# A change to a kernel

A Trainium2 kernel in raw Bass. Each change is traced through the code before it is run; then its result is given, and at the end why.

## The inputs

From the reference program:

~~~python
D_MODEL = 1024
BATCH = 1
SEQ = 256
DEPTH = 1
CHUNK = 64
GLA_HEADS = 4
GLA_DK = 64
GLA_DV = 128
GLA_GATE_RANK = 16
GLA_TAU = 16.0
ATT_HEADS = 8
ATT_DH = 64
IDX_HEADS = 8
IDX_DH = 32
TOPK_MAX = 256
Q_BLOCK = CHUNK
REL_BUCKETS = 32
REL_MAX_DIST = 128
N_GROUPS = 4
EXPERTS_PER_GROUP = 8
N_EXPERTS = N_GROUPS * EXPERTS_PER_GROUP
EXPERT_TOPK = 2
D_EXPERT = 128
EPS = 1e-6
GLA_QK_W = GLA_HEADS * GLA_DK
GLA_V_W = GLA_HEADS * GLA_DV
ATT_W = ATT_HEADS * ATT_DH
IDX_Q_W = IDX_HEADS * IDX_DH
SPLITS = (GLA_QK_W, GLA_QK_W, GLA_V_W, GLA_V_W, GLA_GATE_RANK, ATT_W, ATT_W, ATT_W, IDX_Q_W, IDX_DH, IDX_HEADS, D_MODEL, D_MODEL)
D_IN = 2 * GLA_QK_W + 2 * GLA_V_W + GLA_GATE_RANK + 3 * ATT_W + IDX_Q_W + IDX_DH + IDX_HEADS + 2 * D_MODEL
HEAD_DIM = 64
N_HEADS_FOX = 8
N_HEADS_DIL = 8
D_FOX = N_HEADS_FOX * HEAD_DIM
D_DIL = N_HEADS_DIL * HEAD_DIM
D_MIX = D_FOX + D_DIL
D_PROJ = 3 * D_FOX + 3 * D_DIL + N_HEADS_FOX
BLOCK = 128
ROPE_THETA = 10000.0
NEG = -1e30
def setup_inputs(seed=0):
    out = dict(first_inputs(seed))
    for name, value in second_inputs(seed + 1).items():
        if name != "x":
            out[name + "_2"] = value
    return out
def setup_inputs(seed=0):
    import zlib
    import numpy as np
    out = dict(_drawn_inputs(seed))
    spreads = {}
    factors = {'g_gla': 3.052,
     'g_q': 8.0,
     'g_k': 4.145,
     'b_re': 8.0,
     'q_norm_fox_2': 4.034,
     'q_norm_dil_2': 3.678,
     'k_norm_dil_2': 3.412,
     'out_norm_fox_2': 10.774,
     'out_norm_dil_2': 11.099,
     'b_router_group_2': 15.439,
     'b_router_expert_2': 27.009,
     'norm_ffn_2': 5.396}
    for name, (base, spread) in spreads.items():
        noise = np.random.default_rng([zlib.crc32(name.encode()), seed]).standard_normal(out[name].shape)
        drawn = base * np.exp(spread * noise) if base else spread * noise
        out[name] = jnp.asarray(drawn.astype(out[name].dtype))
    for name, factor in factors.items():
        out[name] = (out[name] * factor).astype(out[name].dtype)
    return out
~~~

## The kernel

This version passes the check below. Parts that the changes do not touch are left out, as marked.

~~~python
from contextlib import ExitStack
import numpy as np
import concourse.bass as bass
from concourse import mybir
F32 = mybir.dt.float32
I32 = mybir.dt.int32
ALU = mybir.AluOpType
ACT = mybir.ActivationFunctionType
AX = mybir.AxisListType
P = 128
T, D = 256, 1024
TT = T // P
# ... lines 13 to 20 left out
NE, NG, EPG = 32, 4, 8
NR_COLS = NG + NE
F1, F2 = 128, 512
EPS = 1e-6
NEG = -1e30
PICKED = -3e38
NEVER = 3e38
SLOTS = 32
NOWHERE = 4 * T
EG = 4
NGRP = NE // EG
RING = 6
SLOT = 4096
QA, KA, VA, RA, AL, QB, KB, VB, QI, KI, WI, GA, GB = (
    0, 256, 512, 1024, 1536, 1552, 2064, 2576, 3088, 3344, 3376, 3384, 4408)
R_MIX, R_FFN, R_MIX2, R_FFN2, R_OFOX, R_ODIL, R_GLA, R_GQ, R_GK, R_FQ, R_FK = (
    0, 8, 16, 24, 32, 36, 40, 41, 42, 43, 44)
NROWS = 45
C_ID, C_AFTER, C_BEFORE, C_ONES, C_UPTO, C_IOTA, C_CHUNK, C_COS, C_SIN, C_TOK, C_FOLD, C_ADM = (
# ... lines 40 to 45 left out
def shape_constants():
    c = np.zeros((P, NCONST1), np.float32)
    i, j = np.arange(P)[:, None], np.arange(P)[None, :]
    c[:, C_ID:C_ID + P] = i == j
    c[:, C_AFTER:C_AFTER + P] = (i > j) & (i // CHUNK == j // CHUNK)
# ... lines 51 to 57 stand in the diff
    inv = (1.0 / np.power(np.float32(10000.0), np.arange(0, DH, 2, dtype=np.float32) / np.float32(DH))).astype(np.float32)
    t, s = np.arange(T)[:, None], np.arange(T)[None, :]
    ang = np.arange(T, dtype=np.float32)[:, None] * inv[None, :]
    def tiles(a):
        return a.reshape(TT, P, -1).transpose(1, 0, 2).reshape(P, -1)
    c[:, C_COS:C_COS + TT * 32] = tiles(np.cos(ang))
    c[:, C_SIN:C_SIN + TT * 32] = tiles(np.sin(ang))
    c[:, C_ADM:C_ADM + TT * T] = tiles(np.where(s < (t // CHUNK + 1) * CHUNK, 0.0, NEG))
    c2 = np.zeros((P, NCONST2), np.float32)
# ... lines 67 to 82 left out
def program(nc, a, out):
    with ExitStack() as ctx:
# ... lines 85 to 90 left out
        x_sb = xx[:, 0:TT * D].rearrange("p (t d) -> p t d", t=TT)
        xnT = xx[:, TT * D:SLOT].rearrange("p (k t) -> p k t", k=KD)
# ... lines 93 to 96 left out
        b_route = sb("b_route", [P, 2, NR_COLS])
# ... lines 98 to 101 left out
        posm = sb("posm", [P, TT, NE + 2 * EG])
# ... lines 103 to 167 left out
        junk = kb3(12, TT, D)
        lg = kb(20, TT * NR_COLS).rearrange("p (t n) -> p t n", t=TT)
        sel = kb(21, TT * NE).rearrange("p (t n) -> p t n", t=TT)
        route_g = kb(22, TT * 2 * 16).rearrange("p (t i n) -> p t i n", t=TT, i=2)
        route_e = kb(23, TT * 2 * 40).rearrange("p (t i n) -> p t i n", t=TT, i=2)
        route_m = kb(24, TT * 2 * 8).rearrange("p (t i n) -> p t i n", t=TT, i=2)
        route_t = kb(25, TT * NG).rearrange("p (t n) -> p t n", t=TT)
        rows = kb(72, P)
        ps = ctx.enter_context(nc.psum_tensor("ps", [P, 8 * 512], F32))
        def bank(b, n=512, o=0):
            return ps[:, b * 512 + o:b * 512 + o + n]
# ... lines 179 to 205 left out
        s_sq = sem("norm_sums")
        s_ms = sem("means")
        s_rt = sem("roots")
        s_xs = sem("norm_scaled")
        s_rs = sem("norm_factors")
        s_ntp = sem("norm_transposed")
        s_nev_a = sem("norm_evacuated_by_act")
# ... lines 213 to 255 left out
        s_fo = sem("forget_product_out")
# ... lines 257 to 265 left out
        s_xn = sem("residual_added")
# ... lines 267 to 274 left out
        s_rl = sem("router_logits")
        s_rexp_in = sem("router_exp_in")
        s_rexp = sem("router_exp")
        s_sel = sem("routed")
        s_cnt = sem("expert_counts")
        s_pos = sem("route_positions")
# ... lines 281 to 306 left out
        ident = const[:, C_ID:C_ID + P]
        ones = const[:, C_ONES:C_ONES + P]
# ... lines 309 to 343 left out
        def _(sp):
            sp.dma_start(const[:, C_ID:C_ID + P], a["shape_const"][:, C_ID:C_ID + P]).then_inc(s_id, 16)
            for tt in range(TT):
                sp.dma_start(x_sb[:, tt, :], a["x"][0][tt * P:(tt + 1) * P, :]).then_inc((s_x, s_x1)[tt], 16)
# ... lines 348 to 436 left out
            sp.wait_ge(s_pos, 2)
# ... lines 438 to 448 left out
                sp.reg_load(rounds[1], nround[0:1, 1:2])
                sp.reg_mov(first[1], 0)
            for n in range(2):
# ... lines 452 to 459 stand in the diff
        x_rstd = stat[:, 174:176]
        m8 = stat[:, 112:120]
        m16 = stat[:, 112:128].rearrange("p (t n) -> p t n", t=TT)
# ... lines 463 to 496 left out
        for b, (wg, we, bg, be) in enumerate((("w_rg", "w_re", "b_rg", "b_re"),
# ... lines 498 to 508 left out
            SMALL.append((b_route[:, b, 0:NG], a[bg][0].partition_broadcast(P)))
            SMALL.append((b_route[:, b, NG:], eb.partition_broadcast(P)))
        SMALL.append((w_fa[:, :, 0:AH], a["w_in_2"][0][:, 6 * 512:].rearrange("(p k) n -> p k n", p=P)))
        SMALL.append((b_fa[:, :], a["b_forget_2"][0].partition_broadcast(P)))
        SMALL.append((g_dil[:, 0, :], a["q_norm_dil_2"][0].partition_broadcast(P)))
        SMALL.append((g_dil[:, 1, :], a["k_norm_dil_2"][0].partition_broadcast(P)))
        N_SMALL = 16 * len(SMALL)
        NTP0 = (0, 4, 12, 16)
# ... lines 517 to 522 stand in the diff
            elif m % 2 == 1:
                eng.wait_ge(s_xn, 2 * (m - 1) + 2 * tt + 2)
            else:
                eng.wait_ge(s_fin_a, tt + 1)
                eng.wait_ge(s_fin_d, tt + 1)
        @block.gpsimd
        def _(pool):
# ... lines 530 to 539 left out
            for tt in range(TT):
                nk = P * (tt + 1)
                pool.wait_ge(s_mask, tt + 1)
                pool.tensor_tensor(bm[tt], bm[tt], pick_mask[:, tt:tt + 1, 0:nk].broadcast_to([P, AH, nk]),
                                   ALU.add).then_inc(s_bm, 1)
# ... lines 545 to 598 left out
        def _(act):
            act.dma_start(gcol[:, 0:KD], a["g_mix"][0].rearrange("(p k) -> p k", p=P)).then_inc(s_gain, 16)
            def root(n):
                act.wait_ge(s_ms, n)
                act.activation(st_r, st_a, ACT.Sqrt).then_inc(s_rt, 1)
            def warm_root(i):
                act.activation(warm[:, 1 + i:2 + i], warm[:, 0:1], ACT.Sqrt)
            def out_sums(i, tt, normalised):
                act.wait_ge(s_on, normalised)
                act.activation(junk_o[i][:, tt, :], o_tm[i][:, tt, :], ACT.Square,
                               accum_out=st_a[:, 2 * i + tt:2 * i + tt + 1]).then_inc(s_osq, 1)
# ... lines 610 to 614 left out
            def both_attentions():
                for i in range(8 + 1):
                    if i < 8:
                        tt, m = PAIRS[i]
                        nk = NKV[tt]
                        for e in range(2):
# ... lines 621 to 623 left out
                            act.activation(p, p, ACT.Exp, scale=-1.0, bias=negmax[:, c:c + 1],
                                           accum_out=rsum[:, c:c + 1]).then_inc(s_fex, 1)
                    if i >= 1:
# ... lines 627 to 631 left out
                        act.activation(two(f_probT[w % 2], nw), two(bank(0), nw), ACT.Copy).then_inc(s_fpT, 1)
                    if i < 8:
                        for e in range(2):
# ... lines 635 to 637 left out
                            act.activation(p, p, ACT.Exp, scale=-1.0, bias=d_negmax[:, c:c + 1],
                                           accum_out=d_rsum[:, c:c + 1]).then_inc(s_dex, 1)
# ... lines 640 to 642 left out
            def norm(m, row):
# ... lines 644 to 648 left out
                def squares():
                    for tt in range(TT):
                        x_ready(act, m, tt)
                        act.activation((junk if m == 0 else junk2)[:, tt, :], x_sb[:, tt, :], ACT.Square,
                                       accum_out=st_a[:, tt:tt + 1]).then_inc(s_sq, 1)
                if m == 0:
                    squares()
                    root(ROOTS["x0"])
                act.wait_ge(s_gain, 16)
                for k in (4, 5, 6, 7) if m == 0 else (0, 1, 4, 5):
                    act.wait_ge(s_ntp, NTP0[m] + k // 2 + 1)
                    act.activation((x_T if m == 0 else xnT)[:, k, :], bank(norm_bank(m) + k // 2, T, (k % 2) * T), ACT.Copy,
                                   scale=gcol[:, row + k:row + k + 1]).then_inc(s_nev_a, 1)
                if m > 0:
                    squares()
                    root(ROOTS[f"x{m}"])
# ... lines 665 to 679 stand in the diff
                if m == 1:
                    for tt in range(TT):
                        act.wait_ge(s_xs, 3 + tt)
                        act.dma_start(xs_dram[tt * P:(tt + 1) * P, :], xs[:, tt, :]).then_inc(s_xd, 16)
            def sparse_attention():
                for i in range(8 + 1):
                    if i < 8:
                        tt, m = PAIRS[i]
                        nk = NKV[tt]
                        for e in range(2):
# ... lines 690 to 692 left out
                            act.activation(p, p, ACT.Exp, scale=-1.0, bias=negmax[:, c:c + 1],
                                           accum_out=rsum[:, c:c + 1]).then_inc(s_ex, 1)
                    if i >= 1:
# ... lines 696 to 699 left out
                        act.activation(two(probT, nw), two(bank(2 * (i % 2)), nw), ACT.Copy).then_inc(s_pT, 1)
            def moe(b):
# ... lines 702 to 706 left out
                def group(n, half):
# ... lines 708 to 710 left out
                    act.activation(pick_T[half], bank(5, T), ACT.Copy).then_inc(s_pkT[0], 1)
                    act.wait_ge(s_ht[0], n1)
                    act.activation(hid[:, 0, :], bank(4, P), ACT.Copy).then_inc(s_hid[0], 1)
                    act.wait_ge(s_y[0], n1)
                    act.activation(y_sb[:, 0:512], bank(4), ACT.Copy).then_inc(s_ysb_a[0], 1)
                def group2(n):
                    for j in range(EG):
                        u1 = act.snap(n * EG + (j + 1))
                        gate(u1, j)
                        if j == 0:
                            act.wait_ge(s_ptp[1], act.snap(n + 1))
                            act.wait_ge(s_scat, act.snap(n * EG + 2))
                            act.activation(pick_T2[:, 0:2 * T], bank(4), ACT.Copy).then_inc(s_pkT[1], 1)
# ... lines 724 to 732 left out
                if b == 0:
                    for tt in range(TT):
                        act.wait_ge(s_last, 2 * tt + 1)
                        act.activation(x_sb[:, tt, 0:512], bank(2 * tt), ACT.Copy).then_inc(s_fin_a, 1)
                else:
                    for n in range(2):
                        act.wait_ge(s_last, 5 + 2 * n)
                        act.activation(x_quarter(2 * n), bank_quarter(2 * n), ACT.Copy).then_inc(s_fin_a, 1)
# ... lines 741 to 745 left out
            act.activation(q_tm[:, 0, :], bank(2), ACT.Copy, scale=x_rstd[:, 0:1]).then_inc(s_pev_a, 1)
# ... lines 747 to 751 left out
            act.activation(idx_tm[:, 0, 384:400], bank(6, GRANK, 296), ACT.Copy).then_inc(s_itm, 1)
            act.wait_ge(s_itp, 1)
            act.activation(qiT, tiles4(6, 2), ACT.Copy).then_inc(s_pev_a, 1)
            for n, dst in ((CH_KB, k_tm), (CH_VB, v_tm)):
                act.wait_ge(s_proj, n + 1)
                act.activation(dst[:, 0, :], bank(2 * (n % 2)), ACT.Copy).then_inc(s_pev_a, 1)
# ... lines 758 to 766 left out
            act.activation(qaT, tiles4(0, 2), ACT.Copy, scale=GDK ** -0.5).then_inc(s_pev_a, 1)
# ... lines 768 to 774 left out
            act.dma_start(scratch.rearrange("h (c i) n -> (h c) i n", i=AH),
                          rel_row[:, :].unsqueeze(1).broadcast_to([P, AH, 512])).then_inc(s_rel_dram, 16)
            act.wait_ge(s_proj, CH_VA + 1)
            act.activation(va[:, 0, :], bank(2), ACT.Copy).then_inc(s_pev_a, 1)
# ... lines 779 to 784 left out
            for n in range(3):
# ... lines 786 to 788 left out
                if n == 0:
                    act.wait_ge(s_go, 1)
                    for i in range(2):
                        act.activation(og.rearrange("p t (n i e) -> p t n i e", n=2, i=2)[:, :, :, i],
                                       bank(6 + i).rearrange("p (t n e) -> p t n e", t=TT, n=2),
                                       ACT.Copy).then_inc(s_gog, 1)
                    root(ROOTS["gla"])
                if n == 1:
                    act.wait_ge(s_gtp, 1)
                    act.activation(gla_T, tiles4(4), ACT.Copy, scale=gcol[:, R_GLA:R_GLA + 1]).then_inc(s_gT, 1)
            act.wait_ge(s_mask, 2)
            act.wait_ge(s_htp, 1)
            act.activation(qT, tiles4(4), ACT.Copy, scale=gcol[:, R_GQ:R_GQ + 1]).then_inc(s_hT_a, 1)
            sparse_attention()
            act.wait_ge(s_otp, 1)
            act.activation(att_T, tiles4(4), ACT.Copy).then_inc(s_oT, 1)
# ... lines 805 to 807 left out
            act.wait_ge(s_rexp_in, 1)
            act.activation(lg, lg, ACT.Exp).then_inc(s_rexp, 1)
            moe(0)
# ... lines 811 to 817 stand in the diff
                if n == 0:
                    act.wait_ge(s_fz, 2)
                    act.activation(f_l, f_z, ACT.Abs).then_inc(s_fe, 1)
# ... lines 821 to 824 left out
                if n == 1:
                    act.wait_ge(s_fc, 1)
                    act.wait_ge(s_clr, 64)
                    for p0, e in ((96, 0), (32, 1)):
                        act.activation(aug_l2[p0:p0 + AH, e],
                                       bank(4, T)[p0:p0 + AH].unsqueeze(1).broadcast_to([AH, AH // 2, T]),
                                       ACT.Copy).then_inc(s_aug, 1)
# ... lines 832 to 841 left out
            act.activation(q2T, tiles4(4), ACT.Copy).then_inc(s_hT_a, 1)
            act.wait_ge(s_proj, CH_BG + 6)
            act.activation(v2_tm[:, 0, :], bank(2), ACT.Copy, scale=x_rstd[:, 0:1]).then_inc(s_pev_a, 1)
# ... lines 845 to 856 left out
            act.activation(lg, lg, ACT.Exp).then_inc(s_rexp, 1)
            moe(1)
        @block.vector
        def _(dve):
            done = [0]
            def step(ins):
                done[0] += 1
                ins.then_inc(s_dve, 1)
                dve.wait_ge(s_dve, done[0])
            def note(ins):
                done[0] += 1
                ins.then_inc(s_dve, 1)
            def rstd(name, n, width):
                dve.tensor_scalar(st_a, st_a, 4.0 / width, 4 * EPS, ALU.mult, ALU.add).then_inc(s_ms, 1)
                dve.wait_ge(s_rt, ROOTS[name])
                dve.wait_ge(s_ms, ROOTS[name])
                step(dve.reciprocal(st_y, st_r))
                step(dve.tensor_tensor(st_z, st_a, st_y, ALU.mult))
                step(dve.scalar_tensor_tensor(out=st_z, in0=st_z, scalar=-1.0, in1=st_y, op0=ALU.mult, op1=ALU.mult))
                step(dve.scalar_tensor_tensor(out=st_y, in0=st_z, scalar=3.0, in1=st_y, op0=ALU.add, op1=ALU.mult))
            def norm(m, row):
                if m == 0:
                    dve.wait_ge(s_gain, 16)
                    for k in range(4):
                        dve.wait_ge(s_ntp, k // 2 + 1)
                        dve.tensor_scalar(x_T[:, k, :], bank(norm_bank(0) + k // 2, T, (k % 2) * T),
                                          gcol[:, row + k:row + k + 1], None, ALU.mult).then_inc(s_nev_d, 1)
                    dve.wait_ge(s_sq, 2)
# ... lines 885 to 889 left out
                    dve.tensor_copy(x_rstd, st_y[:, 0:TT]).then_inc(s_diag, 1)
# ... lines 891 to 893 left out
                    for k in (0, 4):
                        dve.tensor_tensor(xnT[:, k:k + 4, :], x_T[:, k:k + 4, :],
                                          bank(5, T).unsqueeze(1).broadcast_to([P, 4, T]), ALU.mult).then_inc(s_xs, 1)
# ... lines 897 to 900 left out
                for k in (2, 3, 6, 7):
                    dve.wait_ge(s_ntp, NTP0[m] + k // 2 + 1)
                    dve.tensor_scalar(xnT[:, k, :], bank(norm_bank(m) + k // 2, T, (k % 2) * T), gcol[:, row + k:row + k + 1], None,
                                      ALU.mult).then_inc(s_nev_d, 1)
                if m > 0:
# ... lines 906 to 924 stand in the diff
                rstd(name, g, n)
                xv = x.rearrange("p (g n) -> p g n", n=n)
                return dve.tensor_tensor(xv, xv, st_y[:, 0:g].unsqueeze(2).broadcast_to([P, g, n]), ALU.mult)
            def sparse_attention(beside):
                for i in range(8):
# ... lines 930 to 934 left out
                    for e in range(2):
                        c = 8 * tt + 2 * m + e
                        dve.tensor_tensor_reduce(out=prob[i % 2][:, e * T:e * T + nk], in0=bank(4 + e, nk),
                                                 in1=bm[tt][:, 2 * m + e, :], scale=-1.0, scalar=NEVER, op0=ALU.add,
                                                 op1=ALU.min, accum_out=negmax[:, c:c + 1]).then_inc(s_lg, 1)
# ... lines 940 to 968 left out
            def both_attentions():
                for i in range(8):
# ... lines 971 to 975 left out
                    for e in range(2):
                        c = 8 * tt + 2 * m + e
                        dve.tensor_tensor_reduce(out=f_prob[i % 2][:, e * T:e * T + nk], in0=bank(4, nk, e * T),
                                                 in1=const2[:, C2_CAUSAL + tt * T:C2_CAUSAL + tt * T + nk], scale=-1.0,
                                                 scalar=NEVER, op0=ALU.add, op1=ALU.min,
                                                 accum_out=negmax[:, c:c + 1]).then_inc(s_flg, 1)
# ... lines 982 to 986 left out
                    for e in range(2):
                        c = 8 * tt + 2 * m + e
                        dve.tensor_tensor_reduce(out=d_prob[i % 2][:, e * T:e * T + nk], in0=bank(5 + e, nk),
                                                 in1=const2[:, C2_DILMASK + tt * T:C2_DILMASK + tt * T + nk],
                                                 scale=-1.0, scalar=NEVER, op0=ALU.add, op1=ALU.min,
                                                 accum_out=d_negmax[:, c:c + 1]).then_inc(s_dlg, 1)
                    if i == 4:
                        dve.wait_ge(s_proj, CH_BG + 7)
                        dve.tensor_scalar(v2_tm[:, 1, :], bank(3), x_rstd[:, 1:2], None, ALU.mult).then_inc(s_pev_d, 1)
# ... lines 996 to 1000 left out
            def pick_slots(b, c0, i=0):
                shape = [P, TT, EG, SLOTS]
                iota = const[:, C_IOTA:C_IOTA + SLOTS].unsqueeze(1).unsqueeze(1).broadcast_to(shape)
                dve.tensor_tensor(picks[i].rearrange("p t (j s) -> p t j s", j=EG),
                                  posm[:, :, group_columns(c0)].unsqueeze(3).broadcast_to(shape), iota,
                                  ALU.is_equal).then_inc(s_pick[b], 1)
            def weigh_slots(b, c0, picked, i=0):
# ... lines 1008 to 1019 left out
                dve.tensor_tensor(pick_w.rearrange("p t (j s) -> p t j s", j=EG),
                                  picks[i].rearrange("p t (j s) -> p t j s", j=EG),
                                  comb[:, :, group_columns(c0)].unsqueeze(3).broadcast_to(shape),
                                  ALU.mult).then_inc(s_pw, 1)
            def clear_route(b):
                if b == 0:
                    dve.sem_inc(s_pkT[b], 1)
                    dve.sem_inc(s_ysb_a[b], 1)
                    dve.sem_inc(s_ysb_d[b], 1)
                note(dve.memset(route_g[:, :, :, :], NEG))
# ... lines 1030 to 1074 stand in the diff
                step(dve.tensor_reduce(st_a[:, TT:2 * TT], comb[:, :, 0:NE], AX.X, ALU.add))
                step(dve.tensor_tensor(st_a[:, 0:TT], st_a[:, 0:TT], st_a[:, TT:2 * TT], ALU.mult))
                step(dve.reciprocal(st_a[:, 0:TT], st_a[:, 0:TT]))
                step(dve.tensor_tensor(comb[:, :, 0:NE], comb[:, :, 0:NE],
                                       st_a[:, 0:TT].unsqueeze(2).broadcast_to([P, TT, NE]), ALU.mult))
                step(dve.tensor_copy(comb[:, :, NE:], comb[:, :, 0:EG]))
# ... lines 1081 to 1086 stand in the diff
                dve.tensor_copy(nround[0:1, b:b + 1], st_a[0:1, 5:6]).then_inc(s_rounds, 1)
                if b == 0:
                    pick_slots(0, EG, 1)
            def moe(b):
                row = (R_FFN, R_FFN2)[b]
# ... lines 1092 to 1108 left out
                def group(n, r, c_next, half):
# ... lines 1110 to 1114 left out
                    dve.tensor_scalar(token[:, half:half + 1], bank(7, 1, T), float(NOWHERE), None,
                                      ALU.add).then_inc(s_tok, 1)
# ... lines 1117 to 1139 left out
                with dve.Fori(0, rounds) as r:
# ... lines 1141 to 1151 left out
                    dve.tensor_scalar(posm[:, :, :], posm[:, :, :], -float(SLOTS), None,
                                      ALU.add).then_inc(s_posm[b], 1)
                    dve.wait_ge(s_rounds, b + 1)
                    dve.reg_load(rounds, nround[0:1, b:b + 1])
                if b == 0:
                    for tt in range(TT):
                        dve.wait_ge(s_last, 2 * tt + 2)
                        dve.tensor_copy(x_sb[:, tt, 512:1024], bank(2 * tt + 1)).then_inc(s_fin_d, 1)
# ... lines 1160 to 1173 left out
            dve.tensor_scalar(q_tm[:, 1, :], bank(3), x_rstd[:, 1:2], None, ALU.mult).then_inc(s_pev_d, 1)
# ... lines 1175 to 1211 left out
            dve.tensor_copy(rel_rep[:, :].rearrange("p (h c) -> p h c", h=AH),
                            rel_b[:, :].unsqueeze(2).broadcast_to([32, AH, P // AH])).then_inc(s_rep, 1)
# ... lines 1214 to 1236 left out
            group_norm("dsa", arena[:, 0:2048], xs[:, :, :].rearrange("p a b -> p (a b)"), 32, DH).then_inc(s_hn, 1)
# ... lines 1238 to 1277 left out
            for n in range(4):
# ... lines 1279 to 1284 left out
                dve.tensor_tensor(mixT[:, 2 * n:2 * n + 2, :], mixT[:, 2 * n:2 * n + 2, :], gb,
                                  ALU.add).then_inc(s_mix, 1)
            clear_route(0)
            for n, (half, tt) in enumerate(OUT_ORDER):
                xv = x_sb[:, tt, half * 512:half * 512 + 512]
                dve.wait_ge(s_wo, n + 1)
# ... lines 1291 to 1298 stand in the diff
            dve.wait_ge(s_f, 2)
            for tt in range(TT):
                dve.scalar_tensor_tensor(out=f_z[:, tt * AH:(tt + 1) * AH], in0=bank(5, AH, tt * AH),
                                         scalar=x_rstd[:, tt:tt + 1], in1=b_fa[:, :], op0=ALU.mult,
                                         op1=ALU.add).then_inc(s_fz, 1)
            for n, dst in enumerate((q2_tm, k2_tm, q_tm, k_tm, v_tm)):
# ... lines 1305 to 1311 left out
                if n == 1:
# ... lines 1313 to 1320 left out
                    group_norm("dil", arena[:, 20 * 256:28 * 256], kb(12, 2048), 32, DH).then_inc(s_dn, 1)
                if n == 3:
# ... lines 1323 to 1325 left out
                    group_norm("fox", arena[:, 0:2048], kb(12, 2048), 32, DH).then_inc(s_hn, 1)
# ... lines 1327 to 1336 left out
            def add_product(n, i, tt, half, done):
                xv = x_sb[:, tt, half * 512:half * 512 + 512]
                dve.wait_ge(s_wo, 4 + n)
                dve.scalar_tensor_tensor(out=xv, in0=bank(BRANCH_BANK[(i, tt)][half]),
                                         scalar=st_y[:, 2 * i + tt:2 * i + tt + 1], in1=xv, op0=ALU.mult,
                                         op1=ALU.add).then_inc(done, 1)
# ... lines 1343 to 1345 left out
            add_product(1, FOX, 0, 0, s_fo)
            add_product(2, FOX, 0, 1, s_fo)
            forget_outputs(1)
            dilated_outputs(1)
            dve.wait_ge(s_fo, 2)
            add_product(3, DIL, 0, 0, s_xn)
            add_product(4, DIL, 0, 1, s_xn)
            dve.wait_ge(s_osq, 4)
            rstd("out1", 4, AW)
# ... lines 1355 to 1367 stand in the diff
        def _(pe):
            read = [0]
            def mm(dst, w, x, start, stop):
                ins = pe.matmul(dst, w, x, start=start, stop=stop, skip_group_check=True)
                if read[0]:
                    ins.then_inc(s_used, read[0])
                    read[0] = 0
                    return None
                return ins
# ... lines 1377 to 1385 left out
            def transposes(m_count, src, b0, sem_done, every):
                for m in range(m_count):
                    for tt in range(TT):
                        ins = pe.transpose(bank(b0 + m // 2, P, (m % 2) * T + tt * P), src(m, tt), ident)
                        if read[0]:
                            ins.then_inc(s_used, read[0])
# ... lines 1392 to 1394 left out
            def norm(m):
                if m == 0:
                    pe.wait_ge(s_id, 16)
                    for tt in range(TT):
                        x_ready(pe, 0, tt)
                        for k in range(KD):
                            ins = pe.transpose(bank(norm_bank(0) + k // 2, P, (k % 2) * T + tt * P),
                                               x_sb[:, tt, :].rearrange("p (i k) -> p k i", k=KD)[:, k, :], ident)
                            if tt == 1 and k % 2 == 1:
                                ins.then_inc(s_ntp, 1)
                    return
                for tt in range(TT):
                    x_ready(pe, m, tt)
                    for k in range(KD):
                        ins = pe.transpose(bank(norm_bank(m) + k // 2, P, (k % 2) * T + tt * P),
                                           x_sb[:, tt, :].rearrange("p (i k) -> p k i", k=KD)[:, k, :], ident)
                        if tt == 1 and k % 2 == 1:
                            ins.then_inc(s_ntp, 1)
# ... lines 1413 to 1419 stand in the diff
                        read[0] = 0
                    if k % 2 == 1:
                        ins.then_inc(s_ntp, 1)
            def normed_tile(m, tt, k):
                pe.wait_ge((s_nev_a, s_nev_d)[k // 2 % 2], NEV0[m] + 4 * tt + 2 * (k // 4) + k % 2 + 1)
            def router(b, tt):
                for k in range(KD):
                    normed_tile(2 * b + 1, tt, k)
                    if k == 0:
# ... lines 1429 to 1436 stand in the diff
                for tt in range(TT):
                    if tt == 1 and between:
                        between()
                    for k in range(KD):
                        ins = mm(bank(b0 + tt), xnT[:, k, tt * P:(tt + 1) * P], w[:, k, :], k == 0, k == KD - 1)
                ins.then_inc(s_proj, 1)
                read[0] += 1
# ... lines 1444 to 1558 left out
            def out_product(w0, q, src):
                for n, (half, tt) in enumerate(OUT_ORDER):
                    if n < 2:
                        arrived(w0 + half, q)
                    w = slot3(w0 + half, KD, 512)
# ... lines 1564 to 1596 stand in the diff
                rounds = pe.alloc_register(f"pe_rounds{b}")
                done = pe.alloc_register(f"pe_done{b}")
                pe.reg_mov(rounds, 1)
                pe.reg_mov(done, 0)
# ... lines 1601 to 1629 left out
                def gathered_rows(half, q):
                    pe.wait_ge(s_row[half], val(q * 16))
                    for k in range(KD):
                        ins = pe.transpose(bank(6 + k // 4, P, (k % 4) * P), xg_tm[half][:, k * P:(k + 1) * P], ident)
                        if read[0]:
                            ins.then_inc(s_used, read[0])
# ... lines 1636 to 1658 left out
                def group(n, c, q, half, nth=0):
# ... lines 1660 to 1686 left out
                    pe.transpose(bank(4, P), hid_tm[:, 0], ident).then_inc(s_ht[0], 1)
# ... lines 1688 to 2023 left out
            branch_transposes(FOX, 1)
            pe.wait_ge(s_on, 6)
            branch_transposes(DIL, 1)
# ... lines 2027 to 2041 stand in the diff
         "w_out", "g_ffn", "w_rg", "b_rg", "w_re", "b_re", "w_gate", "w_up", "w_down", "norm_mix_2", "w_in_2",
         "b_forget_2", "q_norm_fox_2", "k_norm_fox_2", "q_norm_dil_2", "k_norm_dil_2", "out_norm_fox_2",
         "out_norm_dil_2", "w_out_2", "norm_ffn_2", "w_router_group_2", "b_router_group_2", "w_router_expert_2",
         "b_router_expert_2", "w_gate_2", "w_up_2", "w_down_2")
def kernel(**inputs):
# ... lines 2047 to 2049 left out
    arrays = {n: np.ascontiguousarray(inputs[n]) for n in NAMES}
# ... lines 2051 to 2057 left out
~~~

## The check

Each version is built for the chip and then run in the instruction-level simulator with its race detector on. The run must end, and the outputs must be finite and agree with the reference within bounds. A version can fail by a data race, a semaphore race, a deadlock, NaN or inf, wrong values, a read of memory that it has not written, or a refusal by the build. The simulator fills memory that was never written with NaN and refuses most reads of bytes that still belong to an earlier tile.

## Change 1, to the kernel above

~~~diff
--- before.py
+++ after.py
@@ -51,7 +51,7 @@
     c[:, C_BEFORE:C_BEFORE + P] = i < j
     c[:, C_ONES:C_ONES + P] = 1.0
     c[:, C_UPTO:C_UPTO + P] = i <= j
-    c[:, C_IOTA:C_IOTA + SLOTS] = np.arange(SLOTS)
+    c[:, C_IOTA:C_IOTA + SLOTS] = 1 + np.arange(SLOTS)
     c[:, C_FOLD:C_FOLD + AH] = i % 32 == np.arange(AH)[None, :]
     c[:, C_CHUNK:C_CHUNK + 2] = i // CHUNK == np.arange(2)[None, :]
     c[:, C_TOK:C_TOK + TT] = i + P * np.arange(TT)[None, :] - NOWHERE
@@ -452,8 +452,9 @@
                 sp.wait_ge(s_fin_d, 3 + n)
                 sp.dma_start(out_quarter(2 * n + 1), x_quarter(2 * n + 1)).then_inc(s_out, 16)
             sp.wait_ge(s_out, 64)
-        ROOTS = {"x0": 1, "dsa": 2, "gla": 3, "x1": 4, "x2": 5, "dil": 6, "fox": 7, "out0": 8, "out1": 9,
-                 "x3": 10}
+        ROOTS = {"x0": 1, "dsa": 2, "gla": 3, ("x1", 0): 4, ("x1", 1): 5, "x2": 6, "dil": 7, "fox": 8, "out0": 9,
+                 "out1": 10, ("x3", 0): 11, ("x3", 1): 12}
+        FACTORS = {("x1", 0): 1, ("x1", 1): 2, "x2": 3, ("x3", 0): 4, ("x3", 1): 5}
         st_a, st_r, st_y, st_z = stat[:, 0:32], stat[:, 32:64], stat[:, 64:96], stat[:, 224:256]
         w_idx = stat[:, 96:112]
         warm = stat[:, 168:174]
@@ -517,6 +518,12 @@
         NEV0 = (0, 4, 12, 16)
         def norm_bank(m):
             return 4
+        def tile_place(m, tt, k):
+            if (m, tt) == (3, 0):
+                return bank((0, 2)[k // 2 % 2], P, (2 * (k // 4) + k % 2) * P)
+            return bank(norm_bank(m) + k // 2, P, (k % 2) * T + tt * P)
+        def tile_stat(v, tt):
+            return v[:, 16 + tt:17 + tt]
         def x_ready(eng, m, tt):
             if m == 0:
                 eng.wait_ge((s_x, s_x1)[tt], 16)
@@ -665,15 +672,16 @@
             def norm_by_tile(m, row):
                 for tt in range(TT):
                     x_ready(act, m, tt)
-                    act.activation(junk[:, tt, :], x_sb[:, tt, :], ACT.Square, accum_out=st_a[:, tt:tt + 1]).then_inc(s_sq, 1)
+                    act.activation(junk[:, tt, :], x_sb[:, tt, :], ACT.Square,
+                                   accum_out=tile_stat(st_a, tt)).then_inc(s_sq, 1)
                     for k in (0, 1, 4, 5):
                         act.wait_ge(s_ntp, NTP0[m] + 4 * tt + k // 2 + 1)
-                        act.activation(xnT[:, k, tt * P:(tt + 1) * P],
-                                       bank(norm_bank(m) + k // 2, P, (k % 2) * T + tt * P), ACT.Copy,
+                        act.activation(xnT[:, k, tt * P:(tt + 1) * P], tile_place(m, tt, k), ACT.Copy,
                                        scale=gcol[:, row + k:row + k + 1]).then_inc(s_nev_a, 1)
-                root(ROOTS[f"x{m}"])
-                act.wait_ge(s_rs, m)
+                    act.wait_ge(s_ms, ROOTS[f"x{m}", tt])
+                    act.activation(tile_stat(st_r, tt), tile_stat(st_a, tt), ACT.Sqrt).then_inc(s_rt, 1)
                 for tt in range(TT):
+                    act.wait_ge(s_rs, FACTORS[f"x{m}", tt])
                     act.activation(xs[:, tt, :].rearrange("p (k i) -> p i k", k=KD),
                                    x_sb[:, tt, :].rearrange("p (i k) -> p i k", k=KD), ACT.Copy,
                                    scale=x_rstd[:, tt:tt + 1]).then_inc(s_xs, 1)
@@ -811,7 +819,7 @@
             norm(2, R_MIX2)
             act.wait_ge(s_f, 1)
             act.activation(f_parts, bank(2, T), ACT.Copy).then_inc(s_fpe, 1)
-            act.wait_ge(s_rs, 2)
+            act.wait_ge(s_rs, FACTORS["x2"])
             for n, dst in enumerate((q2_tm, k2_tm, q_tm, k_tm, v_tm)):
                 act.wait_ge(s_proj, CH_BG + n + 1)
                 act.activation(dst[:, 0, :], bank(2 * (n % 2)), ACT.Copy, scale=x_rstd[:, 0:1]).then_inc(s_pev_a, 1)
@@ -906,19 +914,25 @@
                     dve.wait_ge(s_sq, 2 * m + 2)
                     rstd(f"x{m}", TT, D)
                     dve.tensor_copy(x_rstd, st_y[:, 0:TT]).then_inc(s_rs, 1)
-                    dve.wait_ge(s_rs, m)
+                    dve.wait_ge(s_rs, FACTORS[f"x{m}"])
             def norm_tile(m, row, tt):
                 dve.wait_ge(s_xn, 2 * (m - 1) + 2 * tt + 2)
                 for k in (2, 3, 6, 7):
                     dve.wait_ge(s_ntp, NTP0[m] + 4 * tt + k // 2 + 1)
-                    dve.tensor_scalar(xnT[:, k, tt * P:(tt + 1) * P],
-                                      bank(norm_bank(m) + k // 2, P, (k % 2) * T + tt * P),
+                    dve.tensor_scalar(xnT[:, k, tt * P:(tt + 1) * P], tile_place(m, tt, k),
                                       gcol[:, row + k:row + k + 1], None, ALU.mult).then_inc(s_nev_d, 1)
-            def norm_factors(m):
-                dve.wait_ge(s_sq, 2 * m + 2)
-                rstd(f"x{m}", TT, D)
-                dve.tensor_copy(x_rstd, st_y[:, 0:TT]).then_inc(s_rs, 1)
-                dve.wait_ge(s_rs, m)
+            def norm_factors(m, tt):
+                a, r, y, z = [tile_stat(v, tt) for v in (st_a, st_r, st_y, st_z)]
+                dve.wait_ge(s_sq, 2 * m + tt + 1)
+                dve.tensor_scalar(a, a, 4.0 / D, 4 * EPS, ALU.mult, ALU.add).then_inc(s_ms, 1)
+                dve.wait_ge(s_rt, ROOTS[f"x{m}", tt])
+                dve.wait_ge(s_ms, ROOTS[f"x{m}", tt])
+                step(dve.reciprocal(y, r))
+                step(dve.tensor_tensor(z, a, y, ALU.mult))
+                step(dve.scalar_tensor_tensor(out=z, in0=z, scalar=-1.0, in1=y, op0=ALU.mult, op1=ALU.mult))
+                dve.scalar_tensor_tensor(out=x_rstd[:, tt:tt + 1], in0=z, scalar=3.0, in1=y, op0=ALU.add,
+                                         op1=ALU.mult).then_inc(s_rs, 1)
+                dve.wait_ge(s_rs, FACTORS[f"x{m}", tt])
             def group_norm(name, x, sq, g, n):
                 step(dve.tensor_tensor(sq, x, x, ALU.mult))
                 step(dve.tensor_reduce(st_a[:, 0:g], sq.rearrange("p (g n) -> p g n", n=n), AX.X, ALU.add))
@@ -1030,45 +1044,41 @@
                 note(dve.memset(route_e[:, :, :, :], NEVER))
                 step(dve.memset(route_m[:, :, :, :], NEVER))
                 step(dve.memset(route_g[:, :, 0, 8:15], NEVER))
+            def route_tile(b, tt):
+                gl, gr, el, er = [v[:, tt, i, :] for v in (route_g, route_e) for i in range(2)]
+                mg, me = route_m[:, tt, 0, :], route_m[:, tt, 1, :]
+                m_tile, g_off = m16[:, tt, :], route_t[:, tt, 0:NG]
+                dve.wait_ge(s_rl, 2 * b + tt + 1)
+                step(dve.scalar_tensor_tensor(out=lg[:, tt, :], in0=bank(4, NR_COLS, tt * NR_COLS),
+                                              scalar=x_rstd[:, tt:tt + 1], in1=b_route[:, b, :], op0=ALU.mult,
+                                              op1=ALU.add))
+                step(dve.tensor_copy(gl[:, 0:NG], lg[:, tt, 0:NG]))
+                step(dve.max(m_tile, gl[:, 0:8]))
+                step(dve.tensor_copy(mg[:, 0:1], m_tile[:, 0:1]))
+                step(dve.match_replace(gr, mg, gl, PICKED))
+                step(dve.tensor_scalar(g_off, gr[:, 0:NG], PICKED, NEG, ALU.not_equal, ALU.mult))
+                step(dve.tensor_tensor(el[:, 0:NE].rearrange("p (g e) -> p g e", g=NG),
+                                       lg[:, tt, NG:].rearrange("p (g e) -> p g e", g=NG),
+                                       g_off.unsqueeze(2).broadcast_to([P, NG, EPG]), ALU.add))
+                step(dve.max(m_tile, el[:, 0:NE]))
+                step(dve.tensor_copy(me[:, 0:2], m_tile[:, 0:2]))
+                step(dve.match_replace(er, me, el, PICKED))
+                dve.tensor_scalar(sel[:, tt, :], er[:, 0:NE], PICKED, None, ALU.is_equal).then_inc(s_sel, 1)
             def route(b):
-                gl, gr, el, er = route_g[:, :, 0, :], route_g[:, :, 1, :], route_e[:, :, 0, :], route_e[:, :, 1, :]
+                el = route_e[:, :, 0, :]
                 mg, me = route_m[:, :, 0, :], route_m[:, :, 1, :]
-                dve.wait_ge(s_rl, b + 1)
-                for tt in range(TT):
-                    step(dve.scalar_tensor_tensor(out=lg[:, tt, :], in0=bank(4, NR_COLS, tt * NR_COLS),
-                                                  scalar=x_rstd[:, tt:tt + 1], in1=b_route[:, b, :], op0=ALU.mult,
-                                                  op1=ALU.add))
-                step(dve.tensor_copy(gl[:, :, 0:NG], lg[:, :, 0:NG]))
-                note(dve.max(m16[:, 0, :], gl[:, 0, 0:8]))
-                step(dve.max(m16[:, 1, :], gl[:, 1, 0:8]))
-                step(dve.tensor_copy(mg[:, :, 0:1], m16[:, :, 0:1]))
-                note(dve.match_replace(gr[:, 0, :], mg[:, 0, :], gl[:, 0, :], PICKED))
-                step(dve.match_replace(gr[:, 1, :], mg[:, 1, :], gl[:, 1, :], PICKED))
-                g_off = route_t[:, :, 0:NG]
-                step(dve.tensor_scalar(g_off, gr[:, :, 0:NG], PICKED, -NEG, ALU.is_equal, ALU.mult))
-                step(dve.tensor_scalar(g_off, g_off, NEG, None, ALU.add))
-                step(dve.tensor_tensor(el[:, :, 0:NE].rearrange("p t (g e) -> p t g e", g=NG),
-                                       lg[:, :, NG:].rearrange("p t (g e) -> p t g e", g=NG),
-                                       g_off.unsqueeze(3).broadcast_to([P, TT, NG, EPG]), ALU.add))
-                note(dve.max(m16[:, 0, :], el[:, 0, 0:NE]))
-                step(dve.max(m16[:, 1, :], el[:, 1, 0:NE]))
-                step(dve.tensor_copy(me[:, :, 0:2], m16[:, :, 0:2]))
-                note(dve.match_replace(er[:, 0, :], me[:, 0, :], el[:, 0, :], PICKED))
-                step(dve.match_replace(er[:, 1, :], me[:, 1, :], el[:, 1, :], PICKED))
-                dve.tensor_scalar(sel, er[:, :, 0:NE], PICKED, None, ALU.is_equal).then_inc(s_sel, 1)
                 step(dve.tensor_tensor(lg[:, :, 0:NG], lg[:, :, 0:NG], mg[:, :, 0:1].broadcast_to([P, TT, NG]),
                                        ALU.subtract))
                 dve.tensor_tensor(lg[:, :, NG:], el[:, :, 0:NE], me[:, :, 0:1].broadcast_to([P, TT, NE]),
                                   ALU.subtract).then_inc(s_rexp_in, 1)
-                dve.wait_ge(s_sel, b + 1)
+                dve.wait_ge(s_sel, 2 * b + 2)
                 dve.wait_ge(s_pos, b + 1)
                 step(dve.scalar_tensor_tensor(out=posm[:, :, 0:NE],
                                               in0=bank(5, TT * NE).rearrange("p (t n) -> p t n", t=TT), scalar=1.0,
                                               in1=sel, op0=ALU.add, op1=ALU.mult))
-                step(dve.tensor_scalar(posm[:, :, 0:NE], posm[:, :, 0:NE], -1.0, None, ALU.add))
+                pick_slots(b, 0)
                 step(dve.tensor_scalar(posm[:, :, NE:], posm[:, :, 0:2 * EG], -float(SLOTS), None, ALU.add))
                 dve.sem_inc(s_posm[b], 1)
-                pick_slots(b, 0)
                 dve.wait_ge(s_rexp, b + 1)
                 step(dve.tensor_reduce(st_a[:, 0:TT], lg[:, :, 0:NG], AX.X, ALU.add))
                 step(dve.tensor_tensor(comb[:, :, 0:NE], lg[:, :, NG:], sel, ALU.mult))
@@ -1081,6 +1091,7 @@
                 dve.wait_ge(s_cnt, b + 1)
                 weigh_slots(b, 0, 1)
                 step(dve.tensor_reduce(st_a[0:1, 4:5], bank(4, NE)[0:1], AX.X, ALU.max))
+                step(dve.tensor_scalar(st_a[0:1, 4:5], st_a[0:1, 4:5], float(SLOTS), None, ALU.add))
                 step(dve.tensor_scalar(st_a[0:1, 8:16], const[0:1, C_IOTA:C_IOTA + T // SLOTS], float(SLOTS),
                                        st_a[0:1, 4:5], ALU.mult, ALU.is_lt))
                 step(dve.tensor_reduce(st_a[0:1, 5:6], st_a[0:1, 8:16], AX.X, ALU.add))
@@ -1291,8 +1302,11 @@
                 dve.tensor_tensor(xv, bank(2 * tt + half), xv, ALU.add).then_inc(s_xn, 1)
                 if n == 2:
                     norm_tile(1, R_FFN, 0)
+                    norm_factors(1, 0)
+                    route_tile(0, 0)
             norm_tile(1, R_FFN, 1)
-            norm_factors(1)
+            norm_factors(1, 1)
+            route_tile(0, 1)
             route(0)
             moe(0)
             norm(2, R_MIX2)
@@ -1355,13 +1369,16 @@
             dve.sem_inc(s_orf, 1)
             clear_route(1)
             add_product(5, FOX, 1, 0, s_fo)
+            norm_tile(3, R_FFN2, 0)
+            norm_factors(3, 0)
             add_product(6, FOX, 1, 1, s_fo)
             dve.wait_ge(s_fo, 4)
             add_product(7, DIL, 1, 0, s_xn)
-            norm_tile(3, R_FFN2, 0)
+            route_tile(1, 0)
             add_product(8, DIL, 1, 1, s_xn)
             norm_tile(3, R_FFN2, 1)
-            norm_factors(3)
+            norm_factors(3, 1)
+            route_tile(1, 1)
             route(1)
             moe(1)
         @block.tensor
@@ -1413,7 +1430,7 @@
             def norm_tile(m, tt):
                 x_ready(pe, m, tt)
                 for k in range(KD):
-                    ins = pe.transpose(bank(norm_bank(m) + k // 2, P, (k % 2) * T + tt * P),
+                    ins = pe.transpose(tile_place(m, tt, k),
                                        x_sb[:, tt, :].rearrange("p (i k) -> p k i", k=KD)[:, k, :], ident)
                     if read[0]:
                         ins.then_inc(s_used, read[0])
@@ -1429,8 +1446,13 @@
                         normed_tile(2 * b + 1, tt, 1)
                     ins = mm(bank(4, NR_COLS, tt * NR_COLS), xnT[:, k, tt * P:(tt + 1) * P], w_route[b][:, k, :],
                              k == 0, k == KD - 1)
-                if tt == 1:
-                    ins.then_inc(s_rl, 1)
+                ins.then_inc(s_rl, 1)
+            def open_accumulator(b, half, tt):
+                pe.wait_ge(s_xn, 4 * b + 2 * tt + half + 1)
+                mm(bank(2 * tt + half), ident, x_sb[:, tt, half * 512:half * 512 + 512], True, False)
+            def open_quarters(tt, parts):
+                for part in parts:
+                    mm(bank(part, T, tt * T), ident, x_sb[:, tt, part * T:(part + 1) * T], True, False)
             def normed(m, k):
                 pe.wait_ge((s_nev_a, s_nev_d)[k // 2 % 2], NEV0[m] + 2 * (k // 4) + k % 2 + 1)
             def tm_chunk(w, b0, between=None):
@@ -1564,33 +1586,33 @@
                     for k in range(KD):
                         if n == 0 and k % 2 == 0:
                             pe.wait_ge(s_mix, 4 + k // 2 + 1)
+                        if (n, k) == (3, 2):
+                            router(0, 0)
                         ins = mm(bank(2 * tt + half), src[:, k, tt * P:(tt + 1) * P], w[:, k, :], k == 0,
                                  k == KD - 1)
                     ins.then_inc(s_wo, 1)
                     read[0] += n >= 2
                     if n == 2:
                         norm_tile(1, 0)
-                router(0, 0)
+                open_accumulator(0, 0, 0)
                 norm_tile(1, 1)
             def moe(b, q_base):
-                def open_accumulator(half, tt):
-                    pe.wait_ge(s_xn, 4 * b + 2 * tt + half + 1)
-                    mm(bank(2 * tt + half), ident, x_sb[:, tt, half * 512:half * 512 + 512], True, False)
                 router(b, 1)
                 if b == 0:
-                    open_accumulator(0, 0)
-                    open_accumulator(1, 0)
-                    open_accumulator(0, 1)
-                    open_accumulator(1, 1)
+                    open_accumulator(0, 1, 0)
+                    open_accumulator(0, 0, 1)
+                    open_accumulator(0, 1, 1)
                 else:
-                    for part in range(4):
-                        mm(bank(part), ident, x_sb[:, :, part * T:(part + 1) * T], True, False)
-                pe.wait_ge(s_sel, b + 1)
+                    open_quarters(0, (1, 3))
+                    open_quarters(1, range(4))
                 before = const[:, C_BEFORE:C_BEFORE + P]
                 pe.wait_ge(s_nev_a, NEV0[2 * b + 1] + 8)
                 pe.wait_ge(s_nev_d, NEV0[2 * b + 1] + 8)
-                mm(bank(5, 2 * NE), before, sel[:, :, :], True, False)
-                mm(bank(5, NE, NE), ones, sel[:, 0, :], False, True).then_inc(s_pos, 1)
+                pe.wait_ge(s_sel, 2 * b + 1)
+                mm(bank(5, NE, NE), ones, sel[:, 0, :], True, False)
+                mm(bank(5, NE), before, sel[:, 0, :], True, True)
+                pe.wait_ge(s_sel, 2 * b + 2)
+                mm(bank(5, NE, NE), before, sel[:, 1, :], False, True).then_inc(s_pos, 1)
                 mm(bank(4, NE), ones, sel[:, 0, :], True, False)
                 mm(bank(4, NE), ones, sel[:, 1, :], False, True).then_inc(s_cnt, 1)
                 pe.wait_ge(s_xs, 2 * b + 4)
@@ -2027,15 +2049,15 @@
             branch_product(DIL, 0, 1, w_dil)
             pe.wait_ge(s_fo, 2)
             branch_product(FOX, 1, 0, w_fox)
+            norm_tile(3, 0)
             branch_product(FOX, 1, 1, w_fox)
             read[0] += 1
             branch_product(DIL, 1, 0, w_dil)
-            pe.wait_ge(s_fo, 4)
-            norm_tile(3, 0)
+            router(1, 0)
             branch_product(DIL, 1, 1, w_dil)
-            router(1, 0)
+            read[0] += 1
+            open_quarters(0, (0, 2))
             norm_tile(3, 1)
-            read[0] += 1
             moe(1, q1)
 CONSTS = ("shape_const", "shape_const2", "shape_onehot", "shape_heads")
 NAMES = ("x", "g_mix", "w_in", "w_alpha2", "b_alpha", "g_gla", "w_br_gla", "g_q", "g_k", "rel_bias", "w_br_att",
~~~

### Trace

**Step 1. The hunks.**
- C_IOTA becomes 1..32.
- ROOTS is renumbered and FACTORS (for s_rs) is added.
- `tile_place` puts (3,0) transposes in banks 0 and 2. `tile_stat` uses columns 16 and 17 of each stat group.
- ACT `norm_by_tile` takes a Sqrt per tile and waits s_rs per tile. The x2 wait uses FACTORS.
- DVE `norm_tile` reads `tile_place`. `norm_factors(m, tt)` writes x_rstd one column at a time.
- `route` is split into `route_tile` and a tail. s_sel and s_rl now count twice per layer. The `-1.0` on posm goes and `pick_slots` moves up.
- The round count gets `+SLOTS`.
- DVE and PE orders change in both layers.
- PE gains `open_quarters`, and `open_accumulator` moves out of `moe`. The position matmuls on bank 5 are rewritten. `wait_ge(s_fo, 4)` is removed.

**Step 2. Iota and rounds.** Is the one-based position consistent? posm = (pos + 1)·sel gives 0 for an unselected token and 1.. for a selected one. Iota 1..32 matches the first 32, and after `-32` the next 32. For rounds, (1..8)·32 < max + 32 equals (0..7)·32 < max. For max = 40 both count 2. The arithmetic agrees; other readers of C_IOTA, if any, are in omitted lines.

**Step 3. Counters.** s_ms and s_rt run x0 1, dsa 2, gla 3, x1 4 and 5, x2 6, dil 7, fox 8, out 9 and 10, x3 11 and 12, one increment each. s_rs runs 1, 2 (x1), 3 (x2), 4, 5 (x3). s_sq: `2 * m + tt + 1` gives 3, 4 for m=1 and 7, 8 for m=3, and x2 waits 6. s_rl reaches 1, 2, 3, 4 and s_sel the same. All visible waits match.

**Step 4. Stat columns.** Does norm_factors(3, 0) damage `st_y[:, 2*i+tt]`, columns 65 and 67, that add_product 6 to 8 read? `tile_stat` writes 80 and 81, so it does not. ACT's accumulator for tile 0 goes to column 16, while `rstd("out1")` covers 0..31. `dve.sem_inc(s_orf, 1)` is a possible fence, but its waiter is not printed.

**Step 5. route_tile.** `gr != PICKED` times NEG is 0 for the picked group and -1e30 otherwise, as before. mg holds one maximum and seven NEVER values, matched in gl columns 8:15. me holds two maxima and six NEVER values, matched in el columns 32:40. Every read of a fresh result follows a `step`. The tail reads columns that both tiles wrote. This part is sound.

**Step 6. Layer 0 order.** PE runs products n=0..2, `norm_tile(1, 0)`, then product 3 with `router(0, 0)` before k=2. DVE after s_xn=3 evacuates tile 0, waits s_sq 3, then s_rl 1. PE's router waits only on evacuations, which come before DVE's s_rl wait, so no cycle forms. `norm_tile(1, 1)` writes bank 4 only after s_xn=4, which DVE issues behind the logit read of bank 4. The bank is guarded there. `open_accumulator(0, 0, 0)` waits s_xn 1, so bank 0 has been read. read[0] is 1 there and its mm carries the s_used increment; its result is ignored.

**Step 7. Position matmuls.** Old form: one start over `bank(5, 2 * NE)`, then an add with start False into columns 32:64. New form:
`mm(bank(5, NE, NE), ones, sel[:, 0, :], True, False)`
`mm(bank(5, NE), before, sel[:, 0, :], True, True)`
`mm(bank(5, NE, NE), before, sel[:, 1, :], False, True)`.
Does the third add to the first? The Trainium skill's PSUM page says a first matmul clears the written bits of the whole 2 KiB bank in the quadrants written, whichever bytes it writes. The first sets bits on columns 32:64. The second, start True on columns 0:32 of the same bank and all quadrants, clears them. The third finds clear bits and overwrites. Only `before · sel1` remains, and tile 0's expert counts are lost.

For an expert with 8 tokens in tile 0 and 8 in tile 1, tile 1 should have positions 8..15 but gets 0..7. After `+1` both tiles match the same iota slots. Two tokens share a slot, so the one-hot pick sums two rows and the token number is a sum as well. Values remain finite. `skip_group_check=True` is on these calls, so a group check is not what stops them. No line restores the bits.

**Step 8. open_quarters.** Old form for b=1: one matmul per bank covering both tiles. New form: `open_quarters(0, (0, 2))`, then `(0, (1, 3))`, then `open_quarters(1, range(4))`, each with start True on 256 columns. Bank 0 gets x tile 0 in columns 0:256, then the start on 256:512 clears the bits of 0:256. The data stays, but the next matmul without start into columns 0:256 overwrites the residual of tile 0. Accumulation into those banks is in omitted lines, but opening with stop False has that purpose. This is the same fault as Step 7, on all four banks.

**Step 9. tile_place for (3,0).** k=0,1 go to bank 0 columns 0 and 128; k=2,3 to bank 2; k=4,5 back to bank 0; k=6,7 to bank 2. ACT waits `NTP0[3] + 1` = 17 and then reads bank 0. PE reaches k=4 in bank 0 with no wait on s_nev_a. Columns differ but the bank and quadrants are the same, which the hardware reports as a collision. DVE against PE on bank 2 is alike after s_ntp 18. The old layout gave each pair its own bank. Nothing printed orders these accesses; whether the detector works by bank or by bytes is not shown.

**Step 10. Removed `pe.wait_ge(s_fo, 4)`.** `router(1, 0)` now writes bank 4, waiting at k=0 only on ACT evacuations, while add_product 5 or 6 may still have to read it. BRANCH_BANK is omitted, so this stays open. `norm_tile(3, 1)` waits s_xn 8, which DVE issues after its own s_fo 4 wait.

**Step 11. Weighing.** Step 7 happens on every schedule, already in the first MoE, and Step 8 repeats it in the second. Step 9 is a bank overlap with disjoint columns that depends on timing and on the detector's grain. The forecast is finite but wrong values, with a bank conflict the nearest alternative.

Verdict before the run: it gives wrong values (chance of passing: 17 in 100).

### Result

The version failed with a data race.

~~~text
PsumBankConflict: PSUM bank conflict (core 0): Activation READ(ps) and the earlier PE WRITE(ps) both use PSUM bank 0, partitions 0-31, and nothing orders them: the earlier instruction is PE instruction #1649 and engine Activation is only synchronized with PE instructions through #1645.
Prior Instruction I-4165 :  PE Matmult out=[dt.float32@ps_set+384:[[4096, 128], [1, 128]]] in=[dt.float32@const_set:[[812, 128], [1, 128]], dt.float32@xx_set+5:[[4096, 128], [8, 128]]] start_tensor_calc=True stop_tensor_calc=True is_transpose=True tile_size=(128, 128) tile_position=(0, 0)  update:S[norm_transposed]++1
Current Instruction I-889 : ACT Activation wait:S[norm_transposed]>=17 out=[dt.float32@xx_set+2048:[[4096, 128], [1, 128]]] in=[dt.float32@ps_set:[[4096, 128], [1, 128]], 0, dt.float32@gcol_set+24:[[45, 128], [1, 1]], 0] func=ActivationFunctionType.Copy  update:S[norm_evacuated_by_act]++1
~~~

## Trying a fix

Step 9 found this: Activation I-889 waits `norm_transposed` 17, reached by k=1 (#1645), while I-4165 (#1649), k=5, writes bank 0 at column 384. Both readers must await their bank's last transpose: 19 for ACT, 20 for DVE. Steps 7 and 8's start flags are mended too.

~~~diff
--- before.py
+++ after.py
@@ -523,4 +523,7 @@
                 return bank((0, 2)[k // 2 % 2], P, (2 * (k // 4) + k % 2) * P)
             return bank(norm_bank(m) + k // 2, P, (k % 2) * T + tt * P)
+        def tile_done(m, tt, k):
+            pair = 2 + k // 2 % 2 if (m, tt) == (3, 0) else k // 2
+            return NTP0[m] + 4 * tt + pair + 1
         def tile_stat(v, tt):
             return v[:, 16 + tt:17 + tt]
@@ -676,5 +679,5 @@
                                    accum_out=tile_stat(st_a, tt)).then_inc(s_sq, 1)
                     for k in (0, 1, 4, 5):
-                        act.wait_ge(s_ntp, NTP0[m] + 4 * tt + k // 2 + 1)
+                        act.wait_ge(s_ntp, tile_done(m, tt, k))
                         act.activation(xnT[:, k, tt * P:(tt + 1) * P], tile_place(m, tt, k), ACT.Copy,
                                        scale=gcol[:, row + k:row + k + 1]).then_inc(s_nev_a, 1)
@@ -919,5 +922,5 @@
                 dve.wait_ge(s_xn, 2 * (m - 1) + 2 * tt + 2)
                 for k in (2, 3, 6, 7):
-                    dve.wait_ge(s_ntp, NTP0[m] + 4 * tt + k // 2 + 1)
+                    dve.wait_ge(s_ntp, tile_done(m, tt, k))
                     dve.tensor_scalar(xnT[:, k, tt * P:(tt + 1) * P], tile_place(m, tt, k),
                                       gcol[:, row + k:row + k + 1], None, ALU.mult).then_inc(s_nev_d, 1)
@@ -1453,5 +1456,5 @@
             def open_quarters(tt, parts):
                 for part in parts:
-                    mm(bank(part, T, tt * T), ident, x_sb[:, tt, part * T:(part + 1) * T], True, False)
+                    mm(bank(part, T, tt * T), ident, x_sb[:, tt, part * T:(part + 1) * T], tt == 0, False)
             def normed(m, k):
                 pe.wait_ge((s_nev_a, s_nev_d)[k // 2 % 2], NEV0[m] + 2 * (k // 4) + k % 2 + 1)
@@ -1611,5 +1614,5 @@
                 pe.wait_ge(s_sel, 2 * b + 1)
                 mm(bank(5, NE, NE), ones, sel[:, 0, :], True, False)
-                mm(bank(5, NE), before, sel[:, 0, :], True, True)
+                mm(bank(5, NE), before, sel[:, 0, :], False, True)
                 pe.wait_ge(s_sel, 2 * b + 2)
                 mm(bank(5, NE, NE), before, sel[:, 1, :], False, True).then_inc(s_pos, 1)
~~~

ACT now starts on bank 0 after k=5 and DVE on bank 2 after k=7. PE waits for neither between those transposes, so no cycle forms. One start per bank keeps the tile 0 counts and the residual, and the later writes find clear bits. The remaining risk is `router(1, 0)` on bank 4 without the `s_fo` wait, since BRANCH_BANK is not printed. Chance of passing: 72 in 100.

The patched version passed the check.

The run confirms that the waits of 19 and 20 remove the conflict; the patched version was not run on a chip. The patch cures the fault. The message names only ACT's read of bank 0; DVE's wait of 20 applies the same rule to bank 2. The overlap of tile (3, 0)'s first copies with later transposes into the same bank was the fault itself; what the patch gives up is their overlap with transposes into the other bank that come before the bank's last one. Another place is PE's order of k in `norm_tile`, with recounted waits. The start-flag hunks were not run alone and are unproven. Not every later write finds clear bits, as the try put it: the last `before` matmul on bank 5 finds the bits of columns 32:64 set, and so it adds to the tile 0 counts. Bank 4 stays a guess at left-out lines.

## Why change 1 failed

The deciding rule, in the message and in the Trainium skill's PSUM page, is that engines must be kept apart by bank and quadrant; disjoint columns do not help. In the earlier kernel `bank(norm_bank(m) + k // 2, ...)` gave each pair its own bank, so the same wait sufficed. A run on a chip would go wrong when the two overlap in time: that page measures TensorE writes against ScalarE reads raising `PSUM_COLLISION`, with wrong data read.

The trace in hindsight. Step 9 found the pair, the banks and the wait of 17, but left it at "whether the detector works by bank or by bytes is not shown". The PSUM page says that the bank and quadrant decide, not the columns, and the check lists a data race among the failures. Step 11 then called it dependent on timing, although a race detector asks whether anything orders the two, and Step 9 had already found nothing. It ranked Step 7 first because that fault occurs on every schedule and already in the first MoE, yet with `skip_group_check=True`, as on these calls, lost `has_written` bits raise no error and show only when outputs are compared.

Steps 7 and 8 stand by the PSUM rule, though no run isolates them and the matmuls that accumulate onto Step 8's banks are left out. The patched version has neither: on bank 5 the `ones` matmul holds the one start and both `before` matmuls follow without it, and in the second layer only tile 0's `open_quarters` starts each of banks 0 to 3. The bank 4 question of Step 10 is untouched there; the pass shows only that the simulator does not object.

To carry over. When transposes are repacked so that more of them share a PSUM bank, order each reader against every write of another engine to the same bank and quadrant, not only the write of its own columns: the reader waits for the last of those writes, or the later writes wait for the reader. When forecasting what this check reports first, rank an unordered bank access above lost accumulation bits, which under `skip_group_check=True` raise no error of their own.
